# Staging the first seven V pairs through a landing pool, with a shorter ring of E tiles and revised load costs

A Trainium2 kernel in Tile, reviewed for correctness before it was run.

## The reference

~~~python
import numpy as np
def setup_inputs():
    batch, n_heads, seq_len, head_dim = 4, 8, 1024, 64
    return {
        "q": np.random.randn(batch, n_heads, seq_len, head_dim).astype(np.float32) * 0.1,
        "k": np.random.randn(batch, n_heads, seq_len, head_dim).astype(np.float32) * 0.1,
        "v": np.random.randn(batch, n_heads, seq_len, head_dim).astype(np.float32) * 0.1,
        "bias": np.random.randn(1, 1, seq_len, seq_len).astype(np.float32) * 0.1,
    }
def reference(q: np.ndarray, k: np.ndarray, v: np.ndarray, bias: np.ndarray) -> np.ndarray:
    head_dim = q.shape[-1]
    scale = 1.0 / np.sqrt(head_dim)
    scores = scale * np.matmul(q, k.transpose(0, 1, 3, 2))
    scores = scores + bias
    scores_max = np.max(scores, axis=-1, keepdims=True)
    attn = np.exp(scores - scores_max) / (np.sum(np.exp(scores - scores_max), axis=-1, keepdims=True) + 1e-8)
    return np.matmul(attn, v).astype(np.float32)
import numpy as _np_drawn
_drawn = setup_inputs
def setup_inputs():
    _np_drawn.random.seed(101306910)
    return _drawn()
~~~

## The kernel before

This version passed the check below.

~~~python
from contextlib import ExitStack
import concourse.bass as bass
import concourse.tile as tile
from concourse import mybir
from concourse.masks import make_identity
from concourse._compat import with_exitstack
F32 = mybir.dt.float32
BF = mybir.dt.bfloat16
ACTF = mybir.ActivationFunctionType
ALU = mybir.AluOpType
I32, U32, I16, U16 = mybir.dt.int32, mybir.dt.uint32, mybir.dt.int16, mybir.dt.uint16
@with_exitstack
def kernel_body(
    ctx: ExitStack,
    tc: tile.TileContext,
    q: bass.AP,
    k: bass.AP,
    v: bass.AP,
    bias: bass.AP,
    out: bass.AP,
):
    nc = tc.nc
    B, H, S, D = q.shape
    P = 128
    NCH = S // P
    D1 = D + 1
    NP = B * H // 2
    scale = 1.0 / (D ** 0.5)
    qf = q.rearrange("b (g t) (p c) d -> (b g) p t (c d)", t=2, p=P)
    kf = k.rearrange("b (g t) (p c) d -> (b g) p t (c d)", t=2, p=P)
    vf = v.rearrange("b (g t) (p c) d -> (b g) p t c d", t=2, p=P)
    of = out.rearrange("b h (p c) d -> p (b h) c d", p=P)
    bf_ = bias.rearrange("a b (p c) k -> p (a b c) k", p=P)
    GROUPS = (7, 9)
    SPLIT, EARLY = 2, 7
    RING = 9
    LANDS = 5
    NE = 15
    C0 = 3
    SIDE, SIDES = 3, 1
    consts = ctx.enter_context(tc.tile_pool(name="consts", bufs=1))
    land = ctx.enter_context(tc.tile_pool(name="land", bufs=LANDS))
    side = ctx.enter_context(tc.tile_pool(name="side", bufs=SIDES))
    kq = ctx.enter_context(tc.tile_pool(name="kq", bufs=RING))
    ep = ctx.enter_context(tc.tile_pool(name="ep", bufs=NE))
    op = ctx.enter_context(tc.tile_pool(name="op", bufs=5))
    dp = ctx.enter_context(tc.tile_pool(name="dp", bufs=2))
    dy = ctx.enter_context(tc.tile_pool(name="dy", bufs=3))
    de = ctx.enter_context(tc.tile_pool(name="de", bufs=2))
    small = ctx.enter_context(tc.tile_pool(name="small", bufs=4))
    ps_s = ctx.enter_context(tc.tile_pool(name="ps_s", bufs=1, space=bass.MemoryType.PSUM))
    ps_x = ctx.enter_context(tc.tile_pool(name="ps_x", bufs=1, space=bass.MemoryType.PSUM))
    ident = consts.tile([P, P], BF)
    ident8 = consts.tile([P, P], BF)
    warm = consts.tile([P, 1], F32)
    tick = consts.tile([1, 1], BF)
    sgn = consts.tile([P, 1], F32)
    olast = consts.tile([P, 1, D], F32)
    qs = consts.tile([P, NCH, P], BF)
    qz = [consts.tile([P, NCH, P], BF, name=f"qz{x}") for x in range(2)]
    zeros = ep.tile([P, NCH, P], BF, name="E")[:, :4].rearrange("p c q -> p (c q)")
    braw = consts.tile([P, NCH, S], BF)
    VR = 24
    vall = consts.tile([P, VR, NCH, D1], BF)
    b0f = dp.tile([P, S], F32, name="df")
    q0f = dy.tile([P, S], I32, name="dy").bitcast(F32)[:, :2 * C0 * D].rearrange("p (t c d) -> p t c d", t=2, d=D)
    k0f = dp.tile([P, S], F32, name="df").rearrange("p (t c d) -> p t c d", t=2, d=D)
    places = [ps_s.tile([P, 2, 512], F32, name=f"pl{x}") for x in range(3)]
    slots = []
    round_of = []
    first_pair, split_pair, group_of = set(), set(), {}
    pr0 = 0
    for g, n in enumerate(GROUPS):
        heads = list(range(2 * pr0, 2 * (pr0 + n)))
        rounds = []
        a = (len(heads) * 2 // 3 + 1) // 2 * 2
        tail = [(2, c, h, h == heads[a]) for c in (3, 4) for h in heads[a:]]
        assert len(tail) <= a
        middle = [[(0, 3, h, h == heads[0]), (1, 4, h, h == heads[0])] + tail[i:i + 1] for i, h in enumerate(heads[:a])]
        ends = [[[(x, c + x, h, h == heads[0] and (go or g == 0)) for x in range(3)] for h in heads]
                for go, c in enumerate((5, 0) if g % 2 else (0, 5))]
        rounds = ends[0] + middle + ends[1]
        first_pair.add(pr0)
        group_of[pr0] = g
        split_pair.add(heads[a] // 2)
        for r in rounds:
            round_of += [len(slots)] * len(r)
            slots += r
        pr0 += n
    NS = len(slots)
    assert sorted(x[1:3] for x in slots) == sorted((c, h) for c in range(NCH) for h in range(2 * NP))
    first_slot = {}
    last_slot = {}
    for s, x in enumerate(slots):
        first_slot.setdefault(x[2] // 2, s)
        last_slot[x[2] // 2] = s
    before = {}
    at_place = {}
    for s, x in enumerate(slots):
        before[s] = at_place.get(x[0])
        at_place[x[0]] = s
    dslots = set()
    PLAN = (49, 52, 56, 71, 87, 97, 107, 120, 137, 149, 157, 160, 171, 176, 187, 194, 208, 216, 226, 230,
            240)
    raws, lands, arrs = {}, {}, {}
    BESIDE = (0, 1)
    def beside(pr, x):
        raws[pr, x, 0] = t = land.tile([P, 2, NCH, D], BF, name="qk"[x] + "16").rearrange(
            "p t c d -> p (t c d)").rearrange("p (c t d) -> p c t d", t=2, d=D)
        for y in range(2):
            nc.gpsimd.dma_start(out=t[:, :, y, :], in_=(qf, kf)[x][pr][:, y].rearrange("p (c d) -> p c d", d=D))
        return t[:1, NCH - 1, 1, D - 1:]
    def load_k(pr):
        if pr >= EARLY and 1 in BESIDE:
            return beside(pr, 1)
        lands[pr, 1, 0] = t = land.tile([P, 2, NCH, D], BF, name="k16")
        nc.gpsimd.dma_start(out=t.rearrange("p t c d -> p t (c d)"), in_=kf[pr])
        return t[:1, 1, NCH - 1, D - 1:]
    def load_q(pr, cs):
        if pr >= EARLY and 0 in BESIDE:
            return beside(pr, 0)
        t = consts.tile([P, 2, NCH - C0, D], BF, name=f"qrest{pr}") if cs.start else land.tile([P, 2, NCH, D], BF, name="q16")
        lands[pr, 0, cs.start] = t
        to = t[:, :, :cs.stop - cs.start, :]
        nc.gpsimd.dma_start(out=to.rearrange("p t c d -> p t (c d)"),
                            in_=qf[pr][:, :, cs.start * D:cs.stop * D])
        return to[:1, 1, cs.stop - cs.start - 1, D - 1:]
    def load_b(c):
        nc.gpsimd.dma_start(out=braw[:, c, :], in_=bf_[:, c, :])
        return braw[:1, c, S - 1:]
    def load_v(pr):
        for t in range(2):
            nc.gpsimd.dma_start(out=vall[:, (2 * pr + t) % VR, :, :D], in_=vf[pr][:, t])
        return vall[:1, (2 * pr + 1) % VR, NCH - 1, D - 1:D]
    def arrays(pr):
        if pr not in arrs:
            t = {x: kq.tile([P, NCH, P], BF, name=x) for x in (("ko", "ke", "qo", "qe") if pr else ("ko", "qo"))}
            if pr in split_pair:
                t["qs"] = qs
            if pr in first_pair:
                t["qz"] = qz[group_of[pr] % 2]
            arrs[pr] = t
        return arrs[pr]
    def linked(pr):
        return pr + 1 < NP
    def transposes(pr, which, c0, n, tag, px=None):
        if px is None:
            px = ps_x.tile([P, n, P], BF, tag=tag, name="px")
        for c in range(n):
            if (pr, which, c0) in raws:
                nc.tensor.transpose(px[:, c, :], raws[pr, which, c0][:, c].rearrange("p t d -> p (t d)"), ident[:])
                continue
            for t in range(2):
                nc.tensor.transpose(px[t * D:(t + 1) * D, c, :], lands[pr, which, c0][:, t, c, :], ident[:],
                                    tile_position=(0, t * D))
        return px
    def copy_out(pr, which, c0, n, px):
        t = arrays(pr)
        cs = slice(c0, c0 + n)
        if which:
            nc.vector.tensor_copy(t["ko"][:, cs, :], px[:])
        else:
            nc.vector.tensor_scalar(t["qo"][:, cs, :], px[:], sgn[:], None, op0=ALU.mult)
    def double(pr, which, c0, n, part, w):
        t = arrays(pr)
        cs = slice(c0, c0 + n)
        rows = slice(D, P) if part == 1 else slice(0, D)
        to = arrays(pr + 1) if part == 1 else t
        if which:
            w.tensor_copy(to["ke"][rows, cs, :], t["ko"][rows, cs, :])
        else:
            w.tensor_scalar(to[("qe", "qe", "qs", "qz")[part]][rows, cs, :], t["qo"][rows, cs, :], -1.0, 1.0,
                            op0=ALU.mult, op1=ALU.mult)
    def set_beside(pr, which):
        t = side.tile([P, NCH, 2, D], BF, name="side")
        nc.vector.tensor_copy(t.rearrange("p c t d -> p t c d"), lands[pr, which, 0][:])
        raws[pr, which, 0] = t
    def negate(pr):
        t = raws[pr, 0, 0].rearrange("p t c d -> p (t c d)").rearrange("p (c x) -> p c x", x=P)
        nc.vector.tensor_scalar(t, arrs[pr]["qo"][:], -1.0, 1.0, op0=ALU.mult, op1=ALU.mult)
        return t
    def parts(pr, which):
        return ([0] if pr else []) + ([1] if linked(pr) else []) + (
            [] if which else [2] * (pr in split_pair) + [3] * (pr in first_pair))
    def operands(s):
        x, c, h, start = slots[s]
        pr = h // 2
        t = arrs[pr]
        if start:
            return t["ko"], t["qz"] if pr in first_pair else t["qs"]
        return (t["ko"], t["qo"]) if h % 2 else (t["ke"], t["qe"])
    def fill_half(s, b, what):
        x, c, h, start = slots[s]
        kk, qq = operands(s)
        for i in range(4):
            kc = 4 * b + i
            to = places[x][:, b, i * P:(i + 1) * P]
            if what == "b":
                nc.tensor.matmul(to, braw[:, c, :].rearrange("p (kp kc) -> p kc kp", kc=NCH)[:, kc, :], ident8[:],
                                 start=i == 0, stop=False, skip_group_check=True)
            else:
                nc.tensor.matmul(to, kk[:, kc, :], qq[:, c, :], start=False, stop=True, skip_group_check=True)
    def fill(s):
        for what in "bs" if slots[s][3] and s > 1 else "s":
            for b in range(2):
                fill_half(s, b, what)
    etile = {}
    def exp(s, i=0, n=2):
        if i == 0:
            etile[s] = ep.tile([P, NCH, P], BF, name="E")
        e = etile[s].rearrange("p (b c) q -> p b (c q)", b=2)
        nc.scalar.activation(e[:, i:i + n].rearrange("p b x -> p (b x)"),
                             places[slots[s][0]][:, i:i + n].rearrange("p b x -> p (b x)"), ACTF.Exp, scale=scale)
    LOG2E = 1.4426950408889634
    N = NCH * P
    GU, GP, GQ = 0.8694881564, 6.765011344, -6.638109413
    def d_steps(s):
        t = {}
        w = nc.vector
        def fixed():
            t["y"] = dy.tile([P, N], I32, name="dy")
            t["lo"] = t["y"].bitcast(U16).rearrange("p (q w) -> p q w", w=2)[:, :, 0]
            w.tensor_scalar(t["y"][:], places[slots[s][0]].rearrange("p b x -> p (b x)"), scale * LOG2E * 65536.0,
                            127.0 * 65536.0, op0=ALU.mult, op1=ALU.add)
        def frac():
            t["f"] = dp.tile([P, N], F32, name="df")
            w.tensor_scalar(t["f"][:], t["lo"], GU / 65536.0, None, op0=ALU.mult)
        def inner():
            w.scalar_tensor_tensor(t["f"][:], t["f"][:], GP, t["f"][:], op0=ALU.add, op1=ALU.mult)
        def outer():
            w.scalar_tensor_tensor(t["f"][:], t["f"][:], GQ, t["f"][:], op0=ALU.add, op1=ALU.mult)
        def last():
            etile[s] = de.tile([P, NCH, P], BF, name="de")
            w.scalar_tensor_tensor(etile[s].bitcast(U16).rearrange("p c q -> p (c q)"), t["y"][:], 1.0 / 512.0, t["f"][:],
                                   op0=ALU.mult, op1=ALU.add)
        return [(1140, fixed), (655, frac), (1135, inner), (1135, outer), (1135, last)]
    bank = {}
    def av(group, b, tag):
        if b not in bank:
            bank[b] = [ps_x.tile([P, 7, D1], F32, tag=tag, name="po"), []]
        po, units = bank[b]
        j = len(units)
        units += group
        for kc in range(NCH):
            for i, s in enumerate(group):
                nc.tensor.matmul(po[:, j + i, :], etile[s][:, kc, :], vall[:, slots[s][2] % VR, kc, :],
                                 start=j + i + kc == 0, stop=kc == NCH - 1, skip_group_check=True)
    def joined(units):
        out, left = [], list(range(len(units)))
        while left:
            best = left[:1]
            for j in left[1:]:
                run, dj = [left[0], j], j - left[0]
                dc, dh = (units[j][i] - units[left[0]][i] for i in range(2))
                if min(dc, dh) < 0 or dc and dh:
                    continue
                while run[-1] + dj in left and units[run[-1] + dj] == (units[run[-1]][0] + dc, units[run[-1]][1] + dh):
                    run.append(run[-1] + dj)
                best = max(best, run, key=len)
            left = [j for j in left if j not in best]
            (c, h), (c1, h1) = units[best[0]], units[best[-1]]
            k = len(best) - 1
            to = of[:, h, c:c1 + 1:max(1, (c1 - c) // max(1, k)), :] if h == h1 else of[:, h:h1 + 1:(h1 - h) // k, c, :]
            out.append((to, slice(best[0], best[-1] + 1, best[1] - best[0] if k else 1)))
        return out
    def evac(b):
        po, units = bank[b]
        n = len(units)
        rs = small.tile([P, 7, 1], F32, name="rs")
        nc.vector.reciprocal(rs[:, :n, :], po[:, :n, D:D1])
        ob = olast if n == 1 else op.tile([P, 7, D], F32, name="ob")
        nc.vector.tensor_tensor(ob[:, :n, :], po[:, :n, :D], rs[:, :n, :].to_broadcast([P, n, D]), op=ALU.mult)
        return [(to, ob[:, js]) for to, js in joined([slots[u][1:3] for u in units])]
    with tc.manual_schedule():
        half = NCH // 2
        nc.sync.dma_start(out=q0f[:], in_=qf[0][:, :, :C0 * D].rearrange("p t (c d) -> p t c d", d=D))
        nc.scalar.dma_start(out=b0f[:], in_=bf_[:, 0, :])
        for i in range(2):
            nc.sync.dma_start(out=k0f[:, :, i * half:(i + 1) * half].rearrange("p t c d -> p t (c d)"),
                              in_=kf[0][:, :, i * half * D:(i + 1) * half * D])
        nc.vector.memset(zeros, 0.0)
        nc.vector.memset(warm[:], 0.0)
        nc.vector.memset(sgn[:D, :], -1.0)
        nc.vector.memset(sgn[D:, :], 1.0)
        nc.scalar.activation(warm[:], warm[:], ACTF.Exp)
        make_identity(nc, ident[:])
        nc.gpsimd.memset(qz[0][D:, :, :], 0.0)
        nc.gpsimd.memset(qs[D:, :, :], 0.0)
        for c in (1, 2):
            load_b(c)
        load_k(1)
        load_q(1, slice(0, C0))
        load_k(2)
        load_q(2, slice(0, NCH))
        load_v(0)
        for i in range(10):
            nc.tensor.matmul(places[2][:, 0, :], zeros[:, :P], zeros, start=True, stop=True)
        cast = [de.tile([P, NCH, P], BF, name="de").rearrange("p c (t d) -> p c t d", d=D) for i in range(2)]
        qr0 = raws[0, 0, 0] = cast[0][:, half:half + C0]
        kr0 = [x[:, :half] for x in cast]
        raws[0, 1, 0], raws[0, 1, half] = kr0
        t0 = arrays(0)
        nc.vector.memset(vall[:, :, :, D:D1], 1.0)
        nc.vector.memset(qz[1][D:, :, :], 0.0)
        nc.vector.tensor_scalar(ident8[:], ident[:], 1.0 / scale, None, op0=ALU.mult)
        nc.vector.tensor_copy(qr0.rearrange("p c t d -> p t c d"), q0f[:])
        nc.vector.tensor_copy(kr0[0].rearrange("p c t d -> p t c d"), k0f[:, :, :half])
        nc.scalar.copy(braw[:, 0, :], b0f[:])
        nc.scalar.copy(kr0[1].rearrange("p c t d -> p t c d"), k0f[:, :, half:])
        pq = transposes(0, 0, 0, C0, "xa")
        pk = transposes(0, 1, 0, half, "xb")
        pk2 = places[2].bitcast(BF)[:, 1, :half * P].rearrange("p (c x) -> p c x", x=P)
        nc.vector.tensor_scalar(t0["qz"][:D, :C0, :], pq[:D], 1.0, None, op0=ALU.mult)
        copy_out(0, 1, 0, half, pk)
        for i in range(2):
            fill_half(0, i, "b")
        transposes(0, 1, half, half, None, px=pk2)
        copy_out(0, 1, half, half, pk2)
        copy_out(0, 0, 0, C0, pq)
        fill_half(0, 0, "s")
        exp(0, 0, 1)
        for i in range(2):
            fill_half(1, i, "b")
        fill_half(0, 1, "s")
        exp(0, 1, 1)
        double(0, 1, 0, NCH, 1, nc.vector)
        double(0, 0, 0, C0, 1, nc.vector)
        FILL, BIAS, AV = 452, 530, 264
        L_PE, L_FILL, L_ACT, L_DVE = 195, 256, 265, 140
        EXP = 904
        ISSUE, COPY = 420, 7000
        T0 = 8600.0
        bias_at = {0: T0, 1: T0, 2: 9600}
        raw_at = {(1, 1, 0): 10800, (1, 0, 0): 11500, (2, 1, 0): 12700, (2, 0, 0): 14300}
        v_at, vland_at = {}, {0: 16300}
        t_dma = 15500
        DUE = (72, 95, 137, 98, 82, 97, 108, 84, 144)
        t_pe, t_act, t_dve, t_pool = 9050.0, 9740.0, 9600.0, 9000
        filled, used = {0: T0}, {0: 9740 + L_ACT}
        av_done = {}
        e_at = {0: used[0]}
        x_free = {"xa": T0, "xb": T0}
        ready = {("ko", 0): T0, ("qo", 0, 0): T0, ("qz", 0, 0): T0, ("qe1", 1, 0): T0 + 800, ("ke1", 1): T0 + 800}
        q_items = [(1, 0, 0, C0)] + [(p, 0, 0, NCH) for p in range(2, EARLY)] + [(p, 0, C0, NCH - C0) for p in range(SPLIT)]
        q_items += [(p, 0, 0, NCH) for p in range(EARLY, NP)]
        k_items = [(p, 1, 0, NCH) for p in range(1, NP)]
        n1 = EARLY - 1
        pieces = [y for x in zip(k_items[:n1], q_items[:n1]) for y in x] + q_items[n1:n1 + SPLIT]
        pieces += [y for x in zip(k_items[n1:], q_items[n1 + SPLIT:]) for y in x]
        due = {p: d for p, d in zip(range(EARLY, NP), DUE)}
        need_at = {}
        for p, which, c0, n in pieces:
            need_at[p, which, c0] = min(s for s, x in enumerate(slots) if x[2] // 2 == p and (c0 == 0 or x[1] >= c0))
            need_at[p, which, c0] = min(need_at[p, which, c0] - 4 * (0 < c0), due.get(p, NS))
        queue = {x: [s for s, y in enumerate(slots) if y[0] == x] for x in range(3)}
        queue[0].pop(0)
        next_fill, next_act = 1, 1
        avq = list(range(NS))
        acts = [0]
        dav = []
        dve_q = []
        b_tag, closed = [], []
        TR, SWITCH = 56, 190
        LATE, QCOST = 2, 4400
        flight = []
        LAG, AVG = 7, 247
        LATE_LOADS = {"v5": 36000, "q0": 36700, "v6": 39000, "q1": 39800, "b3": 42000, "b4": 43900,
                      "b5": 45800, "b6": 48300, "b7": 49900}
        DEEP = {True: 4, False: 5}
        E1, E2 = 1450, 1050
        free_lands, loads, loads_v = set(), list(range(EARLY, NP)), []
        sp_q, t_sp = [], T0
        AHEAD, SLACK = 90, 300
        LATER = 1500
        DEP = 115
        MARGIN = 160
        VSLACK = 800
        WINDOW, GRACE = 4, 16
        side_q = [x[:3] for x in pieces if SIDE <= x[0] < EARLY and x[2] == 0]
        side_open, side_at = [], {}
        def part(pr, c):
            return C0 if pr < SPLIT and c >= C0 else 0
        def keys(s):
            x, c, h, start = slots[s]
            pr = h // 2
            if start:
                return [("ko", pr), ("qz" if pr in first_pair else "qs", pr, part(pr, c))]
            if h % 2:
                return [("ko", pr), ("qo", pr, part(pr, c))]
            return [("ke", pr), ("ke1", pr), ("qe", pr, part(pr, c)), ("qe1", pr, part(pr - 1, c))]
        def freed(pr, t):
            free_lands.add(pr)
            while loads and loads[0] - LANDS in free_lands:
                load(loads.pop(0), t)
        def issue(at, cost, depth, load, pr, *a):
            nonlocal t_dma
            if 0 < depth <= len(flight):
                what, t = flight[-depth]
                nc.gpsimd.tensor_copy(tick[:], what)
                at = max(at, t + 100)
            at = pool(at, 1450 if load is load_v or load is load_q and pr >= EARLY else 750)
            t_dma = max(t_dma + cost, at + 2200 + cost)
            flight.append((load(pr, *a), t_dma + 200))
            return t_dma + 200
        def load(pr, t):
            raw_at[pr, 1, 0] = issue(t, 1600, LATE, load_k, pr) + LATER
            raw_at[pr, 0, 0] = issue(t, QCOST, LATE, load_q, pr, slice(0, NCH)) + LATER
            for p in [pr - 1] * (pr > EARLY) + [pr] * (pr + 1 == NP):
                loads_v.append(p)
            next_v(t)
        def next_v(t):
            while loads_v and not any(x[2] // 2 == loads_v[0] - VR // 2 and y not in av_done for y, x in enumerate(slots)):
                p = loads_v.pop(0)
                vland_at[p] = issue(t, 1600, LATE + (p > 12), load_v, p) + 2000
                move_v(p)
        def move_v(pr):
            v_at[pr] = vland_at[pr] + VSLACK * (pr >= EARLY) + 300
        def early(kind, pr):
            nonlocal t_dma
            late = kind + str(pr) in LATE_LOADS
            depth = DEEP[late]
            if kind == "k":
                raw_at[pr, 1, 0] = issue(0, E1, depth, load_k, pr) + SLACK
            elif kind == "q":
                cs = slice(0 if pr >= SPLIT else C0, NCH)
                raw_at[pr, 0, cs.start] = issue(0, E1 if pr >= SPLIT else E2, depth, load_q, pr, cs) + SLACK
                if late:
                    raw_at[pr, 0, cs.start] = LATE_LOADS["q%d" % pr]
            elif kind == "v":
                vland_at[pr] = issue(0, E1, depth, load_v, pr)
                if late:
                    vland_at[pr] = LATE_LOADS["v%d" % pr]
                move_v(pr)
            else:
                issue(0, E1, depth, load_b, pr)
                bias_at[pr] = LATE_LOADS["b%d" % pr]
            if late:
                t_dma = LATE_LOADS[kind + str(pr)] - 200
                flight[-1] = flight[-1][0], t_dma + 200
        def doubles(pr, which, c0, n, t2, urgent):
            if not which and pr >= EARLY:
                def run(t3):
                    to = negate(pr)
                    last = parts(pr, 0)[-1]
                    for x in parts(pr, 0):
                        key = (("qe", "qe1", "qs", "qz")[x], pr + (x == 1), 0)
                        sp_q.append((t3 + 360 + L_DVE, lambda t4, x=x, key=key: copy(pr, x, key[0][:2], to, key, t4, x == last)))
                dve_q.append((t2, 0.2 if urgent else 2, 360, run))
                return
            for x in parts(pr, which):
                key = (("ke", "ke1")[x], pr + (x == 1)) if which else (("qe", "qe1", "qs", "qz")[x], pr + (x == 1), c0)
                if which and (pr >= EARLY or x == 1 and pr >= 2):
                    sp_q.append((t2 + L_DVE, lambda t3, x=x, key=key: copy(pr, x, "ke", arrs[pr]["ko"], key, t3)))
                elif which or urgent:
                    cost = (130 if which else 240) + 38 * n
                    def run(t3, x=x, key=key, cost=cost):
                        double(pr, which, c0, n, x, nc.vector)
                        ready[key] = t3 + cost + L_DVE
                    dve_q.append((t2, (0.2, 0.4, 0.4, 0.2)[x] if urgent else 2, cost, run))
                else:
                    double(pr, which, c0, n, x, nc.gpsimd)
                    pool(t2)
                    ready[key] = pool(0, 125 * n + 100) + 300
        def copy(pr, x, name, source, key, t, last=False):
            rows = slice(D, P) if x == 1 else slice(0, D)
            nc.sync.dma_start(out=arrays(pr + (x == 1))[name][rows], in_=source[rows])
            ready[key] = t + (COPY if t_dma > t + 500 else 3500)
            if last:
                freed(pr, ready[key])
        def get(key):
            return ready.get(key)
        def act_free(s=None):
            t = t_act
            for j in range(next_act, len(acts)):
                t = max(t, filled[acts[j]]) + EXP
                if acts[j] == s:
                    break
            return t
        def fill_ready(s):
            p = before[s]
            t = 0.0
            if p is not None:
                if p in used:
                    t = used[p]
                elif p in filled and p not in dslots:
                    t = act_free(p) + L_ACT
                else:
                    return None
            for key in keys(s):
                if get(key) is None:
                    return None
                t = max(t, get(key))
            if slots[s][3]:
                if slots[s][1] not in bias_at:
                    return None
                t = max(t, bias_at[slots[s][1]])
            return t
        def sided(pr, which, c0):
            return SIDE <= pr < EARLY and c0 == 0
        def next_side():
            if side_q and len(side_open) < SIDES and side_q[0] in raw_at:
                pr, which, c0 = side_q.pop(0)
                side_open.append((pr, which, c0))
                def run(t2):
                    set_beside(pr, which)
                    side_at[pr, which, c0] = t2 + 480 + L_DVE
                dve_q.append((raw_at[pr, which, c0], 0.3, 480, run))
                next_side()
        def pe_cands():
            out = []
            for x in range(3):
                if not queue[x] or queue[x][0] > next_fill + WINDOW:
                    continue
                s = queue[x][0]
                r = fill_ready(s)
                if r is not None and (before[s] is None or before[s] in used):
                    cost = FILL + BIAS * bool(slots[s][3] and s > 1)
                    def do(t, s=s, x=x, cost=cost):
                        nonlocal next_fill
                        fill(s)
                        filled[s] = t + cost + L_FILL
                        queue[x].pop(0)
                        next_fill = min([y[0] for y in queue.values() if y], default=NS)
                        if s in PLAN:
                            dslots.add(s)
                            avq.remove(s)
                            start_d(s)
                        else:
                            acts.append(s)
                    out.append((max(t_pe, r), cost, do, 0, s))
            todo = []
            if avq:
                group = [s for s in avq[:1] if round_of[s] == round_of[avq[0]]]
                have = [s for s in group if s in e_at]
                lag = len([s for s in avq[:NE] if s in e_at])
                if len(have) < len(group):
                    group = have if lag >= 7 and have[:1] == avq[:1] else []
                if avq[0] >= NS - 3:
                    group = [s for s in avq[:1] if s in e_at]
                if group and all(slots[s][2] // 2 in v_at for s in group):
                    todo.append((max(max(e_at[s], v_at[slots[s][2] // 2]) for s in group), group))
            if dav:
                todo.append((dav[0][0], [dav[0][1]]))
            if todo:
                r, group = min(todo)
                b = len(closed)
                if b_tag:
                    tag = b_tag[0]
                    group = group[:7 - len(bank[b][1])]
                else:
                    f, tag = min((x_free[y], y) for y in x_free)
                    r = max(r, f)
                cost = AVG * len(group) if len(group) > 1 else AV
                if r < 1e11:
                    def do(t, group=group, b=b, tag=tag, cost=cost):
                        b_tag[:] = [tag]
                        x_free[tag] = 1e12
                        av(group, b, tag)
                        for s in group:
                            if s in dslots:
                                dav.pop(0)
                            else:
                                avq.remove(s)
                            av_done[s] = t + cost
                        next_v(t)
                        n = len(bank[b][1])
                        z = group[-1]
                        if (n == 7 or n == 6 and not (dav and dav[0][0] < t + cost + 600) or len(av_done) == NS
                                or z >= NS - 2 or z >= NS - 10 and round_of[z] != round_of[z + 1]):
                            closed.append(b)
                            b_tag.clear()
                            close(b, tag, t + cost + L_PE)
                    out.append((max(t_pe, r), cost, do, 1, 0))
            if pieces:
                pr, which, c0, n = pieces[0]
                need = need_at[pr, which, c0]
                ring = pr + linked(pr) - RING
                lag = len([s for s in avq[:NE] if s in e_at])
                raw = (side_at if sided(pr, which, c0) else raw_at).get((pr, which, c0))
                if (raw is not None and next_fill >= need - AHEAD and (ring < 0 or last_slot[ring] < next_fill)
                        and (lag < 7 or need - next_fill < 6)):
                    f, tag = min((x_free[y], y) for y in x_free)
                    r = max(f, raw)
                    cost = n * TR + SWITCH * (which not in BESIDE if pr >= EARLY else not sided(pr, which, c0))
                    urgent = need - next_fill < 20
                    if r < 1e11:
                        def do(t, pr=pr, which=which, c0=c0, n=n, tag=tag, cost=cost):
                            x_free[tag] = 1e12
                            pieces.pop(0)
                            px = transposes(pr, which, c0, n, tag)
                            if sided(pr, which, c0):
                                side_open.remove((pr, which, c0))
                                next_side()
                            if pr < EARLY and which == 0 and c0 == 0:
                                freed(pr, t)
                            def run(t2):
                                copy_out(pr, which, c0, n, px)
                                done = t2 + 60 * n + (180 if which else 300)
                                x_free[tag] = done + L_DVE
                                if which:
                                    ready["ko", pr] = done + L_DVE
                                else:
                                    ready["qo", pr, c0] = done + L_DVE
                                doubles(pr, which, c0, n, done, urgent)
                            dve_q.append((t + cost + L_PE, 0 if urgent else 2, 60 * n + (180 if which else 300), run))
                        out.append((max(t_pe, r), cost, do, 2 if next_fill < need - 12 else 0.5, 0))
            return out
        def pool(at, cost=0):
            nonlocal t_pool
            t_pool = max(t_pool, at) + cost
            return t_pool
        def close(b, tag, t):
            units = bank[b][1]
            cost = 230 + 80 + 65 * len(units)
            last = len(av_done) >= NS - 1
            def run(t2):
                stores = evac(b)
                for i, (to, of_) in enumerate(stores):
                    end = last and i == len(stores) - 1
                    w = nc.scalar if end else nc.sync
                    sp_q.append((t2 + cost + L_DVE, lambda t3, to=to, of_=of_, w=w: w.dma_start(out=to, in_=of_), end))
                x_free[tag] = t2 + cost + L_DVE
            dve_q.append((t, 1, cost, run))
        chains, d_wait, open_d = [], [], set()
        def start_d(s):
            steps = d_steps(s)
            def first(t):
                open_d.add(s)
                steps[0][1]()
                used[s] = t + steps[0][0] + L_ACT + 30
                d_wait.append((t + steps[0][0] + DEP, s, steps))
                next_chain(t)
            dve_q.append((filled[s], 0.5, steps[0][0], first))
        def next_chain(t):
            if d_wait and len(chains) < 2:
                r, s, steps = d_wait.pop(0)
                chains.append(steps[1:])
                step(s, chains[-1], max(r, t))
        def step(s, left, t):
            cost = left[0][0]
            def run(t2):
                left.pop(0)[1]()
                if left:
                    step(s, left, t2 + cost + DEP)
                    return
                dav.append((t2 + cost + L_DVE, s))
                dav.sort()
                open_d.discard(s)
                chains[:] = [x for x in chains if x is not left]
                next_chain(t2 + cost)
            dve_q.append((t, 3 if len(left) > 1 else 4, cost, run))
        def pe_pick():
            c = pe_cands()
            if not c:
                return None
            if done_pe in TURNS:
                c.sort(key=lambda x: (x[0], x[3], x[4]))
                return c[TURNS[done_pe] % len(c)]
            fills = [x for x in c if x[3] == 0]
            others = [x for x in c if x[3] != 0]
            if others and NE <= next_act < len(acts) and acts[next_act - NE] not in av_done:
                return min(others, key=lambda x: (x[3] != 1, x[0]))
            now = [x for x in fills if x[0] <= t_pe]
            if now:
                short = len([s for s in avq[:NE] if s in e_at]) > NE - 3
                due = [x for x in others if x[3] in ((0.5, 1) if short else (0.5,)) and x[0] <= t_pe]
                if due and act_free() - FILL - L_FILL - MARGIN > t_pe + due[0][1]:
                    return due[0]
                return min(now, key=lambda x: x[4])
            limit = 1e12
            r = [y for y in (fill_ready(z[0]) for z in queue.values() if z and z[0] <= next_fill + WINDOW) if y is not None]
            if r:
                limit = max(min(r), act_free() - FILL - L_FILL - MARGIN)
            ok = [x for x in others if x[0] + x[1] <= limit + GRACE]
            return min(ok + fills, key=lambda x: (x[0], x[3])) if ok + fills else None
        def dve_pick():
            can = [x for x in dve_q if (x[1] < 4 or len(dav) < 2) and (x[1] != 0.5 or len(open_d) < 3)]
            if not can:
                return None
            if done_dve in D_TURNS:
                can.sort(key=lambda x: (max(x[0], t_dve), x[1]))
                return can[D_TURNS[done_dve] % len(can)]
            best = min(can, key=lambda x: (max(x[0], t_dve), x[1]))
            start = max(best[0], t_dve)
            if best[1] >= 3:
                soon = [x for x in can if x[1] < 3 and x[0] < start + 350]
                if soon:
                    best = min(soon, key=lambda x: (x[0], x[1]))
            return best
        done_pe, done_dve = 0, 0
        TURNS = {53: 1, 88: 1, 89: 0, 96: 1, 97: 3, 109: 0, 131: 0, 153: 3, 155: 3, 160: 0, 167: 1, 168: 2,
                 170: 0, 176: 1, 241: 2, 246: 0, 250: 0, 251: 0, 256: 0, 257: 1, 261: 1, 276: 3, 292: 1, 312:
                 0, 313: 0, 320: 0, 339: 2, 341: 1, 354: 3, 375: 3, 377: 3, 422: 3, 467: 2, 475: 0, 483: 1}
        D_TURNS = {9: 1, 36: 1, 65: 0, 68: 0, 72: 1, 74: 1, 95: 1, 96: 0, 114: 1, 121: 0, 123: 1, 126: 1,
                   131: 1, 163: 1, 166: 1, 176: 1, 187: 2, 190: 1, 191: 1}
        move_v(0)
        for x in ("k3", "q3", "v1", "k4", "q4", "v2", "k5", "q5", "v3", "k6", "q6", "v4") + tuple(LATE_LOADS):
            early(x[0], int(x[1]))
        next_side()
        while next_fill < NS or next_act < len(acts) or avq or dav or dve_q or sp_q:
            c = []
            if next_act < len(acts):
                s = min(x for x in acts[next_act:] if filled[x] <= max(t_act, filled[acts[next_act]]))
                acts.remove(s)
                acts.insert(next_act, s)
                if next_act < NE or acts[next_act - NE] in av_done:
                    r = max(t_act, filled[s], av_done[acts[next_act - NE]] if next_act >= NE else 0)
                    c.append((r, 0))
            d = dve_pick()
            if d:
                c.append((max(t_dve, d[0]), 1))
            p = pe_pick()
            if p:
                c.append((p[0], 2))
            stores = [x for x in sp_q if len(x) == 2 or not x[2] or next_act == len(acts)]
            if stores:
                o = min(stores, key=lambda x: x[0])
                c.append((max(t_sp, o[0]), 3))
            if not c:
                p = min(pe_cands(), key=lambda x: x[0])
                c.append((p[0], 2))
            t, who = min(c)
            if who == 0:
                s = acts[next_act]
                exp(s)
                t_act = t + EXP
                next_act += 1
                used[s] = e_at[s] = t_act + L_ACT
            elif who == 1:
                dve_q.remove(d)
                t_dve = t + d[2]
                done_dve += 1
                d[3](t)
            elif who == 3:
                sp_q.remove(o)
                t_sp = t + ISSUE
                o[1](t)
            else:
                t_pe = t + p[1]
                done_pe += 1
                p[2](t)
_INS = ['q', 'k', 'v', 'bias']
_OUTS = [((4, 8, 1024, 64), 'float32')]
def kernel(**inputs):
    import numpy as _np
    import concourse.bacc as _bacc
    import concourse.tile as _tile
    from concourse import mybir as _mybir
    from concourse.bass_utils import run_bass_kernel_spmd as _run
    nc = _bacc.Bacc("TRN2", target_bir_lowering=False, num_devices=1)
    arrays, args = {}, []
    for name in _INS:
        a = _np.ascontiguousarray(inputs[name])
        if a.dtype.kind in "iu":
            a = a.astype(_np.int64)
        arrays[f"in_{name}_dram"] = a
        args.append(nc.dram_tensor(f"in_{name}_dram", a.shape, _mybir.dt.from_np(a.dtype), kind="ExternalInput").ap())
    for i, (shape, dtype) in enumerate(_OUTS):
        dt = _mybir.dt.from_np(_np.dtype(dtype))
        args.append(nc.dram_tensor(f"out_{i}_dram", shape, dt, kind="ExternalOutput").ap())
    with _tile.TileContext(nc) as tc:
        kernel_body(tc, *args)
    r = _run(nc, [arrays], core_ids=[0])
    got = tuple(r.results[0][f"out_{i}_dram"] for i in range(len(_OUTS)))
    return got[0]
~~~

## The change

V for pairs 0 to 6 now arrives as one casting DMA per pair into a small two-slot landing pool, and VectorE then copies it into `vall`. Pairs 7 and up are still loaded straight into `vall` with two DMAs. The landing pool takes the space of two E tiles, so `NE` falls from 15 to 13. The ones column of `vall` is set earlier, and the schedule model charges Pool issue time and late-load cost by the number of DMAs a load really makes.

~~~diff
--- before.py
+++ after.py
@@ -34,14 +34,16 @@
     GROUPS = (7, 9)
     SPLIT, EARLY = 2, 7
     RING = 9
     LANDS = 5
-    NE = 15
+    NE = 13
+    VL = 2
     C0 = 3
     SIDE, SIDES = 3, 1
     consts = ctx.enter_context(tc.tile_pool(name="consts", bufs=1))
     land = ctx.enter_context(tc.tile_pool(name="land", bufs=LANDS))
     side = ctx.enter_context(tc.tile_pool(name="side", bufs=SIDES))
+    vland = ctx.enter_context(tc.tile_pool(name="vland", bufs=VL))
     kq = ctx.enter_context(tc.tile_pool(name="kq", bufs=RING))
     ep = ctx.enter_context(tc.tile_pool(name="ep", bufs=NE))
     op = ctx.enter_context(tc.tile_pool(name="op", bufs=5))
     dp = ctx.enter_context(tc.tile_pool(name="dp", bufs=2))
@@ -102,9 +104,9 @@
     dslots = set()
     PLAN = (49, 52, 56, 71, 87, 97, 107, 120, 137, 149, 157, 160, 171, 176, 187, 194, 208, 216, 226, 230,
             240)
     raws, lands, arrs = {}, {}, {}
-    BESIDE = (0, 1)
+    BESIDE, INPLACE = (0, 1), 7
     def beside(pr, x):
         raws[pr, x, 0] = t = land.tile([P, 2, NCH, D], BF, name="qk"[x] + "16").rearrange(
             "p t c d -> p (t c d)").rearrange("p (c t d) -> p c t d", t=2, d=D)
         for y in range(2):
@@ -128,11 +130,16 @@
     def load_b(c):
         nc.gpsimd.dma_start(out=braw[:, c, :], in_=bf_[:, c, :])
         return braw[:1, c, S - 1:]
     def load_v(pr):
-        for t in range(2):
-            nc.gpsimd.dma_start(out=vall[:, (2 * pr + t) % VR, :, :D], in_=vf[pr][:, t])
-        return vall[:1, (2 * pr + 1) % VR, NCH - 1, D - 1:D]
+        if pr >= INPLACE:
+            for t in range(2):
+                nc.gpsimd.dma_start(out=vall[:, (2 * pr + t) % VR, :, :D], in_=vf[pr][:, t])
+            return vall[:1, (2 * pr + 1) % VR, NCH - 1, D - 1:D]
+        lands[pr, "v"] = vland.tile([P, 2, NCH, D], BF, name="v16")
+        nc.gpsimd.dma_start(out=lands[pr, "v"].rearrange("p t c d -> p t (c d)"),
+                            in_=vf[pr].rearrange("p t c d -> p t (c d)"))
+        return lands[pr, "v"][:1, 1, NCH - 1, D - 1:]
     def arrays(pr):
         if pr not in arrs:
             t = {x: kq.tile([P, NCH, P], BF, name=x) for x in (("ko", "ke", "qo", "qe") if pr else ("ko", "qo"))}
             if pr in split_pair:
@@ -281,8 +288,9 @@
         nc.vector.memset(zeros, 0.0)
         nc.vector.memset(warm[:], 0.0)
         nc.vector.memset(sgn[:D, :], -1.0)
         nc.vector.memset(sgn[D:, :], 1.0)
+        nc.vector.memset(vall[:, :, :, D:D1], 1.0)
         nc.scalar.activation(warm[:], warm[:], ACTF.Exp)
         make_identity(nc, ident[:])
         nc.gpsimd.memset(qz[0][D:, :, :], 0.0)
         nc.gpsimd.memset(qs[D:, :, :], 0.0)
@@ -299,9 +307,8 @@
         qr0 = raws[0, 0, 0] = cast[0][:, half:half + C0]
         kr0 = [x[:, :half] for x in cast]
         raws[0, 1, 0], raws[0, 1, half] = kr0
         t0 = arrays(0)
-        nc.vector.memset(vall[:, :, :, D:D1], 1.0)
         nc.vector.memset(qz[1][D:, :, :], 0.0)
         nc.vector.tensor_scalar(ident8[:], ident[:], 1.0 / scale, None, op0=ALU.mult)
         nc.vector.tensor_copy(qr0.rearrange("p c t d -> p t c d"), q0f[:])
         nc.vector.tensor_copy(kr0[0].rearrange("p c t d -> p t c d"), k0f[:, :, :half])
@@ -360,9 +367,9 @@
         dav = []
         dve_q = []
         b_tag, closed = [], []
         TR, SWITCH = 56, 190
-        LATE, QCOST = 2, 4400
+        LATE, COSTS = 2, {"k": 3400, "q": 3400, "v": 3400}
         flight = []
         LAG, AVG = 7, 247
         LATE_LOADS = {"v5": 36000, "q0": 36700, "v6": 39000, "q1": 39800, "b3": 42000, "b4": 43900,
                       "b5": 45800, "b6": 48300, "b7": 49900}
@@ -397,25 +404,35 @@
             if 0 < depth <= len(flight):
                 what, t = flight[-depth]
                 nc.gpsimd.tensor_copy(tick[:], what)
                 at = max(at, t + 100)
-            at = pool(at, 1450 if load is load_v or load is load_q and pr >= EARLY else 750)
+            two = pr >= EARLY and load in [load_q] * (0 in BESIDE) + [load_k] * (1 in BESIDE) or load is load_v and pr >= INPLACE
+            at = pool(at, 1500 if two else 750)
             t_dma = max(t_dma + cost, at + 2200 + cost)
             flight.append((load(pr, *a), t_dma + 200))
             return t_dma + 200
         def load(pr, t):
-            raw_at[pr, 1, 0] = issue(t, 1600, LATE, load_k, pr) + LATER
-            raw_at[pr, 0, 0] = issue(t, QCOST, LATE, load_q, pr, slice(0, NCH)) + LATER
+            raw_at[pr, 1, 0] = issue(t, COSTS["k"], LATE, load_k, pr) + LATER
+            raw_at[pr, 0, 0] = issue(t, COSTS["q"], LATE, load_q, pr, slice(0, NCH)) + LATER
             for p in [pr - 1] * (pr > EARLY) + [pr] * (pr + 1 == NP):
                 loads_v.append(p)
             next_v(t)
         def next_v(t):
             while loads_v and not any(x[2] // 2 == loads_v[0] - VR // 2 and y not in av_done for y, x in enumerate(slots)):
+                if loads_v[0] < INPLACE + VL and loads_v[0] - VL not in v_at:
+                    break
                 p = loads_v.pop(0)
-                vland_at[p] = issue(t, 1600, LATE + (p > 12), load_v, p) + 2000
+                vland_at[p] = issue(t, COSTS["v"], LATE + (p > 12), load_v, p) + LATER
                 move_v(p)
         def move_v(pr):
-            v_at[pr] = vland_at[pr] + VSLACK * (pr >= EARLY) + 300
+            if pr >= INPLACE:
+                v_at[pr] = vland_at[pr] + 300
+                return
+            def run(t2):
+                nc.vector.tensor_copy(vall[:, 2 * pr % VR:2 * pr % VR + 2, :, :D], lands[pr, "v"][:])
+                v_at[pr] = t2 + 430 + L_DVE
+                next_v(v_at[pr])
+            dve_q.append((vland_at[pr] + VSLACK * (pr >= EARLY), 0.3, 430, run))
         def early(kind, pr):
             nonlocal t_dma
             late = kind + str(pr) in LATE_LOADS
             depth = DEEP[late]
~~~

## The check

The check is the build for the chip, then a run in the instruction-level simulator with its race detector on. The run must end, and the outputs must be finite and agree with the reference within bounds. The ways it can end:

A. it passes
B. a data race: two accesses to the same memory (SBUF, PSUM or DRAM) that nothing orders, a PSUM bank conflict among them
C. a semaphore race: a wait that different increments can meet, or an increment or clear that is not ordered with a wait and can change what the wait sees
D. deadlock or hang: instructions wait on each other for ever, whether the build finds the cycle, the simulator stops, or the run times out
E. NaN or inf turns up in an output or on the way
F. wrong values: finite, but they differ from the reference by more than the check allows
G. a read of memory that was never written or still holds another tile's data, or an access out of bounds
H. the build refuses the kernel: no space, an operand or instruction that the hardware rules do not allow, or a check of the builder such as low-precision accumulation
I. the chip stops the program with an error

## The review, before the run

**SBUF space.** A `v16` tile is 2·8·64·2 = 2048 B per partition, so `VL = 2` costs 4096 B. An E tile is 8·128·2 = 2048 B, so `NE` 15→13 returns 4096 B. The net change is zero; safe.

**Shapes and dtypes.** `vf[pr]` merges `(c d)` contiguously, and the fp32→bf16 cast stays on gpsimd. The copy into `vall[:, 2 * pr % VR:2 * pr % VR + 2, :, :D]` covers rows 0..13 for pairs 0..6, with [P,2,8,64] on both sides. Safe.

**`vall`.** The ones memset touches only column D and now comes first. For staged pairs `v_at` is set inside `run`, after the copy is emitted, so AV matmuls are traced after their writer. Rows are reused (pair 12 over pair 0) only under the `av_done` test in `next_v`. The new `break` is retried from the copy's `run` and from every AV. Safe.

**E ring.** `exp` is emitted only once `acts[next_act - NE]` is in `av_done`, so slot waits point backwards in the emission order. Safe at 13.

**PSUM.** Banks, start flags and tags are unchanged.

**Forward waits on Pool.** All early loads are emitted before the main loop, so some slot waits point at instructions traced later. The old kernel already did this: `k6` is the sixth `k16` tile in five slots and waits for the transposes of `k1`. So a release counts accessors traced later, and this works if no cycle closes. v2..v6 now wait for the VectorE copies of v0..v4. Those copies sit in `dve_q` at modelled times 16300, 20050, 24400, 28750 and 33100, ahead of work that needs the later Pool loads. That side looks acyclic.

**The tick reads.** The copy is not the only reader of a `v16` tile. `load_v` returns `lands[pr, "v"][:1, 1, NCH - 1, D - 1:]`, and `issue` later runs `nc.gpsimd.tensor_copy(tick[:], what)` on `flight[-depth]`. Pool is therefore also an accessor, and the tile cannot be released before that read.

`flight` fills in this order: 1 k3, 2 q3, 3 v1, 4 k4, 5 q4, 6 v2, 7 k5, 8 q5, 9 v3, 10 k6, 11 q6, 12 v4, 13 v5, 14 q0, 15 v6, 16 q1, 17 b3. Depth is 5 through item 12 and 4 from item 13 on.

- v3 (item 9) needs v1's slot; v1 is ticked before item 8. Fine.
- v4 (item 12) needs v2's slot; v2 is ticked before item 11. Fine.
- v5 (item 13) needs v3's slot; `flight[-4]` is v3, ticked just before the DMA. Fine.
- v6 (item 15) needs v4's or v5's slot. Its own tick is item 11, q6. v4 is ticked only before item 16 (q1), and v5 only before item 17 (b3).

So the v6 DMA waits for a release that needs a tensor_copy behind it on the same Pool stream. The Trainium skill's page "TensorE: Matmul & The Clock Gate" gives GpSimdE a strict FIFO queue, and `tc.manual_schedule()` appears to keep the written order per engine. The throttle itself depends on that order, since for most loads nothing else ties a tick to the next DMA. Both slots are held, so Pool stops at v6. Then q0's tail is the last load issued; q1's tail, b3..b7 and all pairs from 7 up never load.

The old kernel had no such cycle, because V went to `vall`, which is not slot-rotated. With three landing slots, or a late depth of 3, the tick of the displaced tile would come first.

The doubt left is whether the manual schedule may move the ready tick of v4 ahead of the blocked DMA. If it may, the rest looks sound.

Least trusted place: `issue`'s tick on `flight[-depth]` against `VL = 2`, at v6.

A 22%, B 1%, C 1%, D 70%, E 0.5%, F 1%, G 1.5%, H 2.5%, I 0.5%

Forecast: D.

## The result

The version deadlocked.

~~~text
DeadlockException: Deadlock detected!
Tile v16_250 (needed by I-251, InstDMACopy from kernel.py::139) is waiting for a slot of tag 'v16' (without tag= or offset=, a tile's tag is its name) of pool 'vland' (bufs=2); all of that tag's slots are held by v16_241, v16_244.
If the tiles on a line above must be live at the same time, raise bufs= for their tag or give some of them another tag.
  line 778, in kernel: with _tile.TileContext(nc) as tc:
~~~

## The repair

A later version passed the same check. Against the failing version:

~~~diff
--- before.py
+++ after.py
@@ -36,7 +36,7 @@
     RING = 9
     LANDS = 5
     NE = 13
-    VL = 2
+    VL = 3
     C0 = 3
     SIDE, SIDES = 3, 1
     consts = ctx.enter_context(tc.tile_pool(name="consts", bufs=1))
@@ -45,7 +45,7 @@
     vland = ctx.enter_context(tc.tile_pool(name="vland", bufs=VL))
     kq = ctx.enter_context(tc.tile_pool(name="kq", bufs=RING))
     ep = ctx.enter_context(tc.tile_pool(name="ep", bufs=NE))
-    op = ctx.enter_context(tc.tile_pool(name="op", bufs=5))
+    op = ctx.enter_context(tc.tile_pool(name="op", bufs=4))
     dp = ctx.enter_context(tc.tile_pool(name="dp", bufs=2))
     dy = ctx.enter_context(tc.tile_pool(name="dy", bufs=3))
     de = ctx.enter_context(tc.tile_pool(name="de", bufs=2))
@@ -368,7 +368,7 @@
         dve_q = []
         b_tag, closed = [], []
         TR, SWITCH = 56, 190
-        LATE, COSTS = 2, {"k": 3400, "q": 3400, "v": 3400}
+        LATE, COSTS = 3, {"k": 2300, "q": 2300, "v": 2300}
         flight = []
         LAG, AVG = 7, 247
         LATE_LOADS = {"v5": 36000, "q0": 36700, "v6": 39000, "q1": 39800, "b3": 42000, "b4": 43900,
@@ -378,7 +378,7 @@
         free_lands, loads, loads_v = set(), list(range(EARLY, NP)), []
         sp_q, t_sp = [], T0
         AHEAD, SLACK = 90, 300
-        LATER = 1500
+        LATER = 1000
         DEP = 115
         MARGIN = 160
         VSLACK = 800
~~~

## Which parts matter

Each of these was run through the same check:

- the repair without its part at lines 371 to 371 (from `LATE, COSTS = 2, {"k": 3400, "q": 3400, "v": 3400}`) of the failing version: passed the check
- the repair without its part at lines 381 to 381 (from `LATER = 1500`) of the failing version: passed the check
- only the part of the repair at lines 39 to 39 (from `VL = 2`) of the failing version: was refused by the build ("ValueError: Not enough space for pool "de" with 4 kb per partition, max_allocated=0 in MemoryType.SB. There was 3.375 kb per partition left /   Pool allocated at kernel.py:51 /   line 779, in kernel: kernel_body(tc, *args)")
- the repair without its part at lines 48 to 48 (from `op = ctx.enter_context(tc.tile_pool(name="op", bufs=5))`) of the failing version: was refused by the build ("ValueError: Not enough space for pool "de" with 4 kb per partition, max_allocated=0 in MemoryType.SB. There was 3.375 kb per partition left /   Pool allocated at kernel.py:51 /   line 779, in kernel: kernel_body(tc, *args)")
- only the part of the repair at lines 48 to 48 (from `op = ctx.enter_context(tc.tile_pool(name="op", bufs=5))`) of the failing version: deadlocked, as before
- only the part of the repair at lines 371 to 371 (from `LATE, COSTS = 2, {"k": 3400, "q": 3400, "v": 3400}`) of the failing version: deadlocked, as before

## Why

**The fault.** Two settings do not fit together. `VL = 2` gives tag `v16` two slots. Before a load, `issue` reads on Pool the last element that an earlier load wrote, `depth` loads back: `what, t = flight[-depth]`, then `nc.gpsimd.tensor_copy(tick[:], what)`. For staged pairs `load_v` returns a slice of `lands[pr, "v"]`. Each of the tiles of v1 to v6 therefore has two readers, the VectorE copy in `move_v` and this later Pool read, and can be released only after both. (v0 is loaded outside `issue` and has no Pool read.)

**The order on Pool.** The early loads run k3, q3, v1, k4, q4, v2, k5, q5, v3, k6, q6, v4, v5, q0, v6, q1, b3, then b4 to b7. The depth is `DEEP[False]` = 5 up to v4 (item 12) and `DEEP[True]` = 4 from v5 (item 13).

- Before v5 the tick reads item 9, v3. v5 needs v3's slot, so this works.
- Before q0 the tick reads item 10, k6.
- Before v6 (item 15) the tick reads item 11, q6.
- Before q1 (item 16) the tick reads item 12, v4.
- Before b3 (item 17) the tick reads item 13, v5.

In code order the v6 DMA comes first, and the ticks of v4 and v5 follow it on the same engine. The v6 DMA waits for a slot held by v4 or v5, and neither can be released before a tick that stands behind that DMA. That closes the cycle.

**The message.** Each load from v4 to v6 produces a tick, a tile and a DMA. If tiles and instructions share one counter, as v16_250 beside I-251 suggests, each load takes three numbers. v4, v5 and v6 would then lie at offsets 0, 3 and 9, because q0 stands between v5 and v6. The message has 241, 244 and 250, which are those offsets. The waiter is v6, and the holders are v4 and v5.

**What cures it.** Read from the code, `VL = 3` is the cure; the repair without it was not run. With three slots v6 takes v3's place, and v3 was ticked before v5, two loads earlier on Pool. This removes the cycle and does not silence a check.

The change `op` 5→4 has no part in this cycle, but it is required for space. A third landing tile takes 2·8·64·2 = 2048 B per partition. `VL = 3` alone was refused with 3.375 kb left where `de` needs 4 kb. Dropping one `ob` tile returns 7·64·4 = 1792 B. The repair without the `op` line was refused in the same way, and the `op` line alone still deadlocked.

**What does not matter.** The line with `LATE` and `COSTS` alone still deadlocked, and the repair without it passed. `LATE` feeds `load` and `next_v`, not `early`, which uses `DEEP`. The repair without the `LATER` line also passed. Each was removed singly; `VL` and `op` changed with both others left out was not run.

**Not settled.** The message does not say which reader of v4 and v5 was outstanding. No run removed only the Pool read or changed only `DEEP[True]`. `DEEP[True] = 3` would make v6's own tick read item 12, v4, before its DMA (not run). The VectorE copy of v4 is modelled at about 33100, and no reason is visible in the code for it to depend on v6.

## On a chip

The build stopped with the exception, so no program reached a chip. If the same order were lowered, Pool would wait for a release that cannot come before its own later instruction and would hang: the skill page "Debugging Trainium Hangs" lists an unsatisfiable set of waits as a cause of hangs, and "TensorE: Matmul & The Clock Gate" gives GpSimdE a strict FIFO queue. No run shows this on silicon.

## The review in hindsight

The forecast of D was right, and so was the place: v6 in `issue`, against `VL = 2`. The deciding step was to treat the tick as a reader: "Pool is therefore also an accessor, and the tile cannot be released before that read." Numbering the `flight` list then showed v3 ticked in time for v5, and v4 and v5 ticked only after v6. The doubt it kept, that the ready tick of v4 might move ahead of the blocked DMA, is answered by the exception if the Pool read was the outstanding reader, which the message does not state.

One sentence is right but names its setting loosely. "With three landing slots, or a late depth of 3" should have named `DEEP[True]`. Read as `LATE`, it points at a setting that `early` never uses, and the run with `LATE = 3` and the new costs alone still deadlocked. The review found the memory change neutral but did not note that a third slot would not fit unless another pool shrank; the build refused exactly that.

## What to carry to other kernels

When data moves into a rotating pool, list every reader of the tile, including reads used only to pace or synchronise, and find where each stands in its engine's order. If the loading engine also does such a read some number of loads later, check trip by trip that the displaced tile's read comes before the load that needs its slot. Raising `bufs` can cure such a cycle only if the space exists, so count bytes per partition over all pools together.
